# A change to a kernel

A Trainium2 kernel in raw Bass. Each change is traced through the code before it is run; then its result is given, and at the end why.

## The inputs

From the reference program:

~~~python
D_MODEL = 1024
BATCH = 1
SEQ = 1024
DEPTH = 1
DEC_BATCH = 8
DEC_SEQ = 8
PAST_LEN = 2048
PAGE_SIZE = 128
N_HEADS = 8
HEAD_DIM = 64
ATT_WIDTH = N_HEADS * HEAD_DIM
IDX_HEADS = 8
IDX_DIM = 64
TOPK_MAX = 256
Q_BLOCK = 128
HG_HEADS = 4
HG_DK = 128
HG_DV = 128
HG_QK_WIDTH = HG_HEADS * HG_DK
HG_WIDTH = HG_HEADS * HG_DV
HG_CHUNK = 64
PLE_DIM = 256
RMS_EPS = 1e-6
IN_SPLITS = (ATT_WIDTH, ATT_WIDTH, ATT_WIDTH, ATT_WIDTH, IDX_HEADS * IDX_DIM, IDX_DIM, IDX_HEADS, HG_QK_WIDTH, HG_QK_WIDTH, HG_WIDTH, HG_WIDTH, D_MODEL, D_MODEL)
N_IN = sum(IN_SPLITS)
kernel_name = "hybrid_dsa_hgrn2_gated_merge_step"
_drawn_inputs = setup_inputs
def setup_inputs(seed: int = 0) -> dict:
    key = jax.random.key(seed)
    ks = jax.random.split(key, 24)
    n_pages = PAST_LEN // PAGE_SIZE
    n_used = DEC_BATCH * n_pages
    n_phys = n_used + n_used // 4
    def nrm(k, shape, scale):
        return jax.random.normal(k, shape, jnp.float32) * scale
    perm = jax.random.permutation(ks[0], n_phys)
    page_table = perm[:n_used].reshape(DEC_BATCH, n_pages).astype(jnp.int32)
    lb_noise = nrm(ks[1], (DEPTH + 1, HG_QK_WIDTH), 0.3)
    hgrn_lb_logits = lb_noise.at[DEPTH].add(1.0)
    return {
        "x_prompt": nrm(ks[2], (BATCH, SEQ, D_MODEL), 1.0),
        "x_sample": nrm(ks[3], (DEC_BATCH, DEC_SEQ, D_MODEL), 1.0),
        "p_prompt": nrm(ks[4], (DEPTH, BATCH, SEQ, PLE_DIM), 1.0),
        "p_sample": nrm(ks[5], (DEPTH, DEC_BATCH, DEC_SEQ, PLE_DIM), 1.0),
        "cache_k": nrm(ks[6], (DEPTH, n_phys, PAGE_SIZE, N_HEADS, HEAD_DIM), 1.0),
        "cache_v": nrm(ks[7], (DEPTH, n_phys, PAGE_SIZE, N_HEADS, HEAD_DIM), 1.0),
        "cache_kidx": nrm(ks[8], (DEPTH, n_phys, PAGE_SIZE, IDX_DIM), 1.0),
        "state_hgrn": nrm(ks[9], (DEPTH, DEC_BATCH, HG_HEADS, HG_DK, HG_DV), 0.5),
        "page_table": page_table,
        "g_pre": 1.0 + nrm(ks[10], (DEPTH, D_MODEL), 0.05),
        "g_post": 1.0 + nrm(ks[11], (DEPTH, D_MODEL), 0.05),
        "w_in": nrm(ks[12], (DEPTH, D_MODEL, N_IN), D_MODEL ** -0.5),
        "hgrn_lb_logits": hgrn_lb_logits,
        "hgrn_norm_g": 1.0 + nrm(ks[13], (DEPTH, HG_DV), 0.05),
        "w_branch_a": nrm(ks[14], (DEPTH, ATT_WIDTH, D_MODEL), ATT_WIDTH ** -0.5),
        "w_branch_b": nrm(ks[15], (DEPTH, HG_WIDTH, D_MODEL), HG_WIDTH ** -0.5),
        "w_out": nrm(ks[16], (DEPTH, D_MODEL, D_MODEL), D_MODEL ** -0.5),
        "w_ple_gate": nrm(ks[17], (DEPTH, D_MODEL, D_MODEL), D_MODEL ** -0.5),
        "w_ple_proj": nrm(ks[18], (DEPTH, PLE_DIM, D_MODEL), PLE_DIM ** -0.5),
    }
def setup_inputs(seed=0):
    import zlib
    import numpy as np
    out = dict(_drawn_inputs(seed))
    spreads = {}
    factors = {}
    for name, (base, spread) in spreads.items():
        noise = np.random.default_rng([zlib.crc32(name.encode()), seed]).standard_normal(out[name].shape)
        drawn = base * np.exp(spread * noise) if base else spread * noise
        out[name] = jnp.asarray(drawn.astype(out[name].dtype))
    for name, factor in factors.items():
        out[name] = (out[name] * factor).astype(out[name].dtype)
    return out
~~~

## The kernel

This version passes the check below. Parts that the changes do not touch are left out, as marked.

~~~python
import concourse.bass as bass
from concourse import mybir
from contextlib import ExitStack
fp32 = mybir.dt.float32
bf16 = mybir.dt.bfloat16
f32r = mybir.dt.float32r
i32 = mybir.dt.int32
u8 = mybir.dt.uint8
ALU = mybir.AluOpType
ACT = mybir.ActivationFunctionType
AX = mybir.AxisListType
P = 128
D = 1024
KD = D // P
SEQ, BS, TS = 1024, 8, 8
NS = BS * TS
NT = SEQ + NS
QT = SEQ // P
TILES = QT + 1
H, HD = 8, 64
AW = H * HD
HP = AW // P
TOPK = 256
FIRST_SEL = TOPK // P
HH = 4
PAST, PAGE = 2048, 128
NPG = PAST // PAGE
SK = PAST + NS
PLE = 256
EPS = 1e-6
# ... lines 31 to 33 left out
NW = 2
TC = 384
LEVELS = 7
# ... lines 37 to 39 left out
def rows_of(i):
    return P if i < QT else NS
# ... lines 42 to 48 stand in the diff
            assert a + words <= WORDS, a + words
            pad = a % 8
# ... lines 51 to 53 left out
        PS = ctx.enter_context(nc.psum_tensor("PS", [P, 8 * 512], fp32))
        top = [0]
        def take(words):
            a = top[0]
            top[0] += words
            return place_at(a, words)
        ident = take(128)
# ... lines 61 to 63 left out
        levelm = take(1024).bitcast(u8).rearrange("p (l h t) -> p l h t", l=8, h=HH)
# ... lines 65 to 70 left out
        epst = take(1)
        zero = take(1)
        gpre = take(KD)
        hgg = take(1)
        lbl_t = take(8).rearrange("p (r h) -> p r h", r=2)
# ... lines 76 to 84 stand in the diff
            return t[:, :].rearrange("p (k n) -> p k n", k=k)
        take(-top[0] % 16)
        HN = top[0]
        hnT = take(KD * NT).rearrange("p (k t) -> p k t", k=KD)
        hn_lo = rounded("hn_lo", HN, KD, NT)
        Y = top[0]
# ... lines 91 to 96 left out
        W0 = top[0]
        wbuf = [take(KD * WC).rearrange("p (k n) -> p k n", k=KD) for _ in range(NW)]
        Z = top[0]
        moff = [P * i * (i + 1) // 2 for i in range(QT + 1)]
        def at(start):
            place = [start]
            def here(words):
                a = place[0]
                place[0] += words
                return place_at(a, words)
            return here
        xa = at(Z)
        xt = [xa(D) for _ in range(3)]
        sq_junk = xa(D)
        NREL = 3
        xb = at(Z)
# ... lines 113 to 119 stand in the diff
        Wz = xb(BS * NS).rearrange("p (b t) -> p b t", b=BS)
        wis = xb(TILES * H).rearrange("p (i h) -> p i h", i=TILES)
        kiT = xb(NT)
        NGB = 3
        xm = at(Z)
# ... lines 125 to 129 left out
        ZS = Z + 5 * NT + moff[QT] // 2 + SK // 2
# ... lines 131 to 136 left out
        isc_s = xc(SK)
        NJ = QT - FIRST_SEL + 1
        U, XM, CA, TB, AC = [xc(NJ).bitcast(i32) for _ in range(5)]
        CN, RR = xc(NJ), xc(NJ)
        xq = at(ZS + n_isc + SK + 7 * NJ)
        qiT = xq(HP * NT).rearrange("p (k t) -> p k t", k=HP)
        xq = at(ZS + n_isc + SK + 7 * NJ)
# ... lines 144 to 147 left out
        xq = at(ZS)
# ... lines 149 to 153 left out
        Pp = [xe(SEQ) for _ in range(NPP)]
        PTp = [xe(SEQ).rearrange("p (j t) -> p j t", t=P) for _ in range(2)]
        mx, nm, rsum, rinv = [xe(4) for _ in range(4)]
# ... lines 157 to 163 stand in the diff
        NPB = NPG + 1
        PTs = xf(NPB * P).rearrange("p (j t) -> p j t", j=NPB)
        Qz = xf(HP * BS * 32).rearrange("p (k b h q) -> p k b h q", k=HP, b=BS, h=4)
# ... lines 167 to 174 left out
        oT = hq
# ... lines 176 to 182 left out
        xh = at(ZM)
        S0 = [four(xh(C)) for _ in range(2)]
        hvm = [xh(C) for _ in range(2)]
# ... lines 186 to 210 stand in the diff
            for c in range(c0, c0 + n, WC):
                units.append((mat, kc, c, WC))
                for half in range(2):
# ... lines 214 to 253 left out
        seg_unit = {name: slots[a][2] for name, (a, b) in seg.items()}
# ... lines 255 to 258 left out
        def t_parts(n, dst):
            ps = slot_ps(n)
            two = ps[:, 0:1024].rearrange("p (j t) -> p j t", j=2)[:, :, 0:TC]
            return [(two, dst[:, 0:2 * TC].rearrange("p (j t) -> p j t", j=2)),
                    (ps[:, 1024:1024 + NT - 2 * TC], dst[:, 2 * TC:NT])]
        def bank(b, n=1):
            return PS[:, 512 * b:512 * (b + n)]
# ... lines 266 to 300 left out
        def sem(name):
            if name not in made:
                made[name] = ctx.enter_context(nc.semaphore(name))
            return made[name]
# ... lines 305 to 314 left out
        def serial(eng):
            count = {}
            def run(ins, s_):
                count[s_.name] = count.get(s_.name, 0) + 1
                ins.then_inc(s_, 1)
                eng.wait_ge(s_, count[s_.name])
# ... lines 321 to 327 left out
        def _(sp):
            stores = 0
            def store(o, i):
                nonlocal stores
                sp.dma_start(o, i).then_inc(sem("stored"), 16)
# ... lines 333 to 344 left out
            def units_to(n):
                nonlocal nu
                for u in range(nu, min(n, len(units))):
                    mat, kc, c, w = units[u]
                    if u >= NW:
                        sp.wait_ge(*raw_free(u - NW))
                    sp.dma_start(wbuf[u % NW][:, 0:kc, 0:w],
                                 mat[0].rearrange("(k p) n -> p k n", p=P)[:, :, c:c + w])\
                      .then_inc(sem(f"unit_load{u % NW}"), 16)
                nu = max(nu, n)
# ... lines 355 to 367 stand in the diff
                    store(ki_s[0].rearrange("b t d -> (b t) d"), kiN[0:NS, QT, 0:64])
            units_to(seg_unit["gates"] + 1)
            n_silu = 0
            for g, n in enumerate(range(*seg["gates"])):
                kind, _l, u, half, blk = slots[n]
                units_to(u + 2)
                if kind in ("ga", "hg"):
                    n_silu += 1
                    sp.wait_ge(sem("gate_silu"), n_silu)
# ... lines 377 to 388 stand in the diff
            store(v_s[0].rearrange("b t h d -> (b t) (h d)"), VN[0:NS, QT, :])
            sp.wait_ge(sem("att_pv"), NA)
            sp.wait_ge(sem("stored"), 16 * stores)
            sp.wait_ge(sem("hn_whole"), 1)
            def page_load(dst, cache, b, g, s_):
                r = sp.value_load(pt_sb[0:1, b * NPG + g:b * NPG + g + 1], min_val=0, max_val=cache.shape[1] - 1)
                sp.dma_start(dst, cache[0][bass.ds(r, 1), :, :, :].rearrange("a p h d -> p (a h d)"))\
                  .then_inc(s_, 16)
            for kind, b, x in smp_plan:
                if kind == "K":
                    n = b * NPG + x
                    if n >= NKP:
                        sp.wait_ge(sem("kpage_turned"), n - NKP + 1)
                    page_load(kpage[n % NKP], ck, b, x, sem(f"kpage_load{n % NKP}"))
                elif kind == "V":
                    for g in range(NPG):
                        n = b * NPG + g
# ... lines 406 to 412 stand in the diff
            def gates_to(m):
                nonlocal ngl
                for g in range(ngl, min(m, len(back))):
                    if g >= NGL:
                        sp.wait_ge(sem("gate_used"), g - NGL + 1)
                    sp.dma_start(gl[g % NGL], gates_d[back[g]]).then_inc(sem(f"gate_load{g % NGL}"), 16)
                ngl = max(ngl, m)
            units_to(seg_unit["merge"] + NW)
            for b in range(NGB):
                sp.wait_ge(sem(f"gate_stored{b}"), 16 * len(range(b, 2 * HP + 2 * KD, NGB)))
            sp.wait_ge(sem("unit_used"), seg_unit["merge"])
            gates_to(2 * HP)
            sp.wait_ge(sem("hg_state"), QT)
            store(s_p[0, 0].rearrange("h k v -> k h v"), S)
            for b in range(BS):
                sp.wait_ge(sem("hg_state"), QT + b + 1)
# ... lines 429 to 443 stand in the diff
                src = p_p[0, 0, P * i:P * i + P, :] if i < QT else p_s[0].rearrange("b t d -> (b t) d")
                sp.dma_start(ptile[i % 2][0:r, :], src).then_inc(sem(f"out_x{i % 2}"), 16)
            out_load(0)
            out_load(1)
            for i in range(TILES):
# ... lines 449 to 451 left out
                sp.dma_start(dst, yN[i % 2][0:r, :]).then_inc(sem(f"y_stored{i % 2}"), 16)
                if i + 2 < TILES:
                    out_load(i + 2)
            for b in range(2):
                sp.wait_ge(sem(f"y_stored{b}"), 16 * ((TILES + 1 - b) // 2))
                sp.wait_ge(sem(f"state_stored{b}"), 16 * (BS // 2))
            sp.wait_ge(sem("stored"), 16 * stores)
        @block.gpsimd
        def _(pool):
            run = serial(pool)
            s_ = sem("consts")
            run(nc.gpsimd.memset(ident, 0.0), s_)
            run(nc.gpsimd.affine_select(out=ident, in_=ident, compare_op=ALU.not_equal, fill=1.0, base=0,
# ... lines 465 to 471 stand in the diff
            def mask(view, tests):
                run(nc.gpsimd.memset(view, 1.0), s_)
                for base, cm, pattern in tests:
                    run(nc.gpsimd.affine_select(out=view, in_=view, compare_op=ALU.is_ge, fill=0.0, base=base,
                                                pattern=pattern, channel_multiplier=cm), s_)
            run(nc.gpsimd.memset(q_eq, 0.0), s_)
            for d in range(-7, 8):
                run(nc.gpsimd.affine_select(out=q_eq, in_=q_eq, compare_op=ALU.not_equal, fill=1.0, base=8 * d,
                                            pattern=[[-1, NS]], channel_multiplier=1), s_)
# ... lines 481 to 484 left out
            for h in range(2):
                run(nc.gpsimd.affine_select(out=row_of, in_=row_of, compare_op=ALU.not_equal, fill=1.0,
                                            base=-TS * h, pattern=[[-32, HP], [-1, TS]], channel_multiplier=1), s_)
            mask(b_of[0:NS], [(0, 1, [[-8, BS]]), (7, -1, [[8, BS]])])
            mask(rep_h[0:H], [(0, -8, [[1, NS]]), (7, 8, [[-1, NS]])])
            run(nc.gpsimd.memset(sel_b[0:NS], 0.0), s_)
            for h in range(2):
# ... lines 492 to 511 stand in the diff
                for u in range(ns, min(m, SPLIT)):
                    mat, kc, c, w = units[u]
                    pool.wait_ge(sem(f"unit_load{u % NW}"), 16 * (u // NW + 1))
                    if u >= 2:
                        pool.wait_ge(sem("unit_used"), u - 1)
                    hi, lo, raw = w_hi[u % 2][:, 0:kc, 0:w], w_lo[u % 2][:, 0:kc, 0:w], wbuf[u % NW][:, 0:kc, 0:w]
# ... lines 518 to 529 stand in the diff
                                        pattern=[[-1, NS]], channel_multiplier=1), sem("idx_masked"))
            run(nc.gpsimd.affine_select(out=v.rearrange("p (b q) -> p b q", b=BS),
                                        in_=v.rearrange("p (b q) -> p b q", b=BS), compare_op=ALU.is_ge, fill=FLOOR,
                                        base=TS - 1, pattern=[[TS, BS], [0, TS]], channel_multiplier=-1),
                sem("idx_masked"))
            pool.wait_ge(sem("idx_weighed"), 5 * BS)
            for i in range(FIRST_SEL):
                v = mb_p[:, moff[i]:moff[i + 1]]
                run(nc.gpsimd.memset(v, 0.0), s_)
                run(nc.gpsimd.affine_select(out=v, in_=v, compare_op=ALU.is_ge, fill=-BIG, base=P * i,
                                            pattern=[[-1, P * (i + 1)]], channel_multiplier=1),
                    s_ if i < FIRST_SEL - 1 else sem("causal_bias"))
            for g, n in enumerate(range(*seg["gates"])):
                split_to(slots[n][2] + 2)
                if slots[n][0] in ("ga", "hg"):
                    pool.wait_ge(*freed(n))
                    run(nc.gpsimd.tensor_tensor(gb[g % NGB], gb[g % NGB], zt[g % 2], ALU.mult), sem("gate_silu"))
# ... lines 547 to 552 stand in the diff
                    continue
                r = rows_of(i)
                pool.wait_ge(sem("hg_exp"), j + 1)
                if ln >= 2:
                    pool.wait_ge(sem("hg_pairs"), lv_list[ln - 2] + 1)
# ... lines 558 to 568 stand in the diff
                    mat, kc, c, w = units[u]
# ... lines 570 to 572 left out
                    else:
                        pe.wait_ge(sem(f"unit_load{u % NW}"), 16 * (u // NW + 1))
# ... lines 575 to 594 left out
            for i in range(TILES):
# ... lines 596 to 600 left out
                for k in range(KD):
                    last = tr(o[:, k, 0:r], xt[i % 3][0:r, P * k:P * k + P], ident[0:r, 0:r])
# ... lines 603 to 608 stand in the diff
            rn = 0
# ... lines 610 to 627 left out
            for i, c, h in idx_steps:
                o = ring()
                p0, w = 64 * (h % 2), min(512, P * (i + 1) - c)
# ... lines 631 to 634 left out
            def weigh(b, ci, m):
                c, w = chunks_s[ci]
                pe.wait_ge(sem("idx_relu_s"), m + 1)
# ... lines 638 to 648 stand in the diff
                    if ci < 4:
                        pe.wait_ge(sem("kic_kept"), 4 * b + ci + 1)
# ... lines 651 to 661 left out
            pe.wait_ge(sem("idx_sample_kept"), 1)
# ... lines 663 to 678 left out
            def scores(n):
# ... lines 680 to 684 left out
                        pe.wait_ge(sem("topk_bias"), i - FIRST_SEL + 1)
                    else:
                        pe.wait_ge(sem("causal_bias"), 1)
                p0 = 64 * (h % 2)
# ... lines 689 to 705 left out
            def pv(n):
# ... lines 707 to 710 left out
                p0 = 64 * (h % 2)
# ... lines 712 to 725 left out
            pe.wait_ge(sem("topk_bias"), NJ)
# ... lines 727 to 753 left out
                        .then_inc(sem("smp_scores"), 1)
# ... lines 755 to 779 left out
                    mm(ring2()[:, 0:HP * TS], outm, row_of, start=True, stop=True).then_inc(sem("smp_out"), 1)
# ... lines 781 to 856 left out
            pe.wait_ge(sem("hg_out_kept"), TILES)
            pe.wait_ge(sem("hg_state"), QT + BS)
# ... lines 859 to 870 stand in the diff
            pe.wait_ge(sem("out_weights"), 16 * 4)
# ... lines 872 to 913 left out
        def _(act):
# ... lines 915 to 921 stand in the diff
                run(A(hn_hi[:, :, t], hnT[:, :, t], ACT.Copy), sem("hn_high"))
            for i in range(TILES):
# ... lines 924 to 926 left out
                run(A(rs[0:r, i:i + 1], ss[0:r, i:i + 1], ACT.Sqrt, scale=1.0 / D, bias=epst[0:r, :]), sem("x_root"))
# ... lines 928 to 933 left out
            def keep(n):
                kind, layout, u, half, blk = slots[n]
# ... lines 936 to 976 left out
            for b in range(BS):
                for c in range(4):
                    o = ring()
                    if b >= 1 and c == 0:
                        act.wait_ge(sem("idx_weighed"), 5 * b - 1)
                    run(A(kiTc[0:64, 512 * c:512 * c + 512], o[0:64, :], ACT.Copy), ch)
                    run(A(kiTc[64:128, 512 * c:512 * c + 512], o[0:64, :], ACT.Copy), sem("kic_kept"))
                    run(A(stat[0:1, 0:1], zero[0:1, :], ACT.Copy), sem("ring_free"))
                for c, w in chunks_s:
                    o = ring()
                    if m >= NREL:
                        act.wait_ge(sem("idx_weighed"), m - NREL + 1)
                    run(A(rel[m % NREL][0:NS, 0:w], o[0:NS, 0:w], ACT.Relu, scale=HD ** -0.5), sem("idx_relu_s"))
# ... lines 990 to 995 stand in the diff
                if g >= NGB:
# ... lines 997 to 1000 left out
                run(A(d1, p1, ACT.Sigmoid), ch if silu else free_sem["act", n % 2])
                if silu:
                    if g >= 2:
                        act.wait_ge(sem("gate_silu"), g - 1)
                    (p0, d0), (p1, d1) = t_parts(n, zt[g % 2])
                    run(A(d0, p0, ACT.Copy), ch)
# ... lines 1007 to 1014 stand in the diff
                act.wait_ge(sem("k_turned"), i + 1)
                o = bank(6 + i % 2).rearrange("p (k t) -> p k t", k=HP)
                run(A(KT[:, :, P * i:P * i + r], o[:, :, 0:r], ACT.Copy), sem("k_kept"))
            act.wait_ge(sem("stored"), 16 * 4)
# ... lines 1019 to 1024 left out
            for n in range(NA + 3):
                if n < NA:
# ... lines 1027 to 1033 left out
                    run(A(Pp[n % NPP][:, 0:nk], bank(2 * (n % 2), 2)[:, 0:nk], ACT.Exp, bias=nm[:, n % 4:n % 4 + 1],
                          scale=HD ** -0.5, accum_out=rsum[:, n % 4:n % 4 + 1]), sem("att_exp"))
# ... lines 1036 to 1048 left out
                        act.wait_ge(sem("smp_scores"), 5 * b + c - 1 if c >= 2 else 5 * (b - 1) + c + 3)
# ... lines 1050 to 1068 left out
                    act.wait_ge(sem("smp_out"), b + 1)
                    run(A(attT[:, :, SEQ + TS * b:SEQ + TS * b + TS],
                          o[:, 0:HP * TS].rearrange("p (k q) -> p k q", k=HP), ACT.Copy), sem("ring2_free"))
            act.wait_ge(sem("smp_out"), BS)
# ... lines 1073 to 1084 left out
            gated = 0
# ... lines 1086 to 1100 left out
            for j, (i, kind) in enumerate(jobs):
# ... lines 1102 to 1105 left out
                if kind == "start":
# ... lines 1107 to 1109 left out
                    run(A(el[:, :, 0:1] if i < QT else el, last, ACT.Exp), sem("hg_el_ready"))
                if kind == "end":
                    act.wait_ge(sem("hg_kd_turned"), i + 1)
                    if i >= 1:
                        act.wait_ge(sem("hg_update"), i)
                    run(A(KdN[0:r, :, :], four(bank(7))[0:r, :, :], ACT.Copy), sem("hg_kd_kept"))
            act.wait_ge(sem("hg_out_kept"), TILES)
            act.wait_ge(sem("hg_state"), QT + BS)
            for h in range(HH):
# ... lines 1119 to 1137 stand in the diff
                act.wait_ge(sem("out_hturned"), i + 1)
                o = bank(2, 2).rearrange("p (k t) -> p k t", k=KD)
                run(A(hT[:, :, 0:r], o[:, :, 0:r], ACT.Copy), sem("out_hkept"))
# ... lines 1141 to 1143 left out
                run(A(sgo[0:r, :], bank(4, 2)[0:r, :], ACT.Sigmoid), sem("out_sig"))
        @block.vector
        def _(dve):
# ... lines 1147 to 1152 stand in the diff
                t = slice(P * i, P * i + rows_of(i))
                dve.wait_ge(sem("hn_high"), i + 1)
# ... lines 1155 to 1182 left out
            for h in range(H):
                p0 = 64 * (h % 2)
# ... lines 1185 to 1188 left out
            for b in range(BS):
                run(V.tensor_copy(Wz[0:NS, b, TS * b:TS * b + TS], Wm[0:NS, TS * b:TS * b + TS]),
                    ch if b < BS - 1 else sem("idx_spread"))
            for m, (i, c, h) in enumerate(idx_steps):
# ... lines 1193 to 1196 left out
                if h == 0:
                    run(V.tensor_scalar(dst, src, wis[:, i, 0:1], None, ALU.mult), sem("idx_summed"))
# ... lines 1199 to 1229 stand in the diff
                run(V.tensor_scalar(eq, v, t, None, ALU.is_equal), ch)
                run(V.tensor_tensor_scan(cs, ones[0:r, 0:1].broadcast_to([r, w]), eq, 0.0, ALU.mult, ALU.add), ch)
                run(V.scalar_tensor_tensor(out=eq, in0=cs, scalar=RR[0:r, j:j + 1], in1=eq, op0=ALU.is_le,
                                           op1=ALU.mult), ch)
                run(V.scalar_tensor_tensor(out=eq, in0=v, scalar=t, in1=eq, op0=ALU.is_gt, op1=ALU.add), ch)
# ... lines 1235 to 1240 stand in the diff
                    nk, q = P * (i + 1), n % 4
                    dve.wait_ge(sem("att_scores"), n + 1)
                    run(V.tensor_reduce(mx[:, q:q + 1], bank(2 * (n % 2), 2)[:, 0:nk], AX.X, ALU.max), ch)
                    run(V.tensor_scalar(nm[:, q:q + 1], mx[:, q:q + 1], -HD ** -0.5, None, ALU.mult), sem("att_max"))
# ... lines 1245 to 1260 left out
            for h in range(H):
                p0 = 64 * (h % 2)
# ... lines 1263 to 1267 left out
                    dve.wait_ge(sem("smp_scores"), 5 * b + x + 1)
# ... lines 1269 to 1279 left out
                        dve.wait_ge(sem("smp_out"), b)
# ... lines 1281 to 1283 left out
            gated = 0
# ... lines 1285 to 1303 left out
                run(V.tensor_tensor(attT[:, k, :], attT[:, k, :], gl[k % NGL], ALU.mult), sem("gated"))
                run(V.memset(stat[0:1, 1:2], 0.0), sem("gate_used"))
            def diff(j):
# ... lines 1307 to 1315 left out
                if kind == "end":
                    blk = P if i < QT else TS
# ... lines 1318 to 1322 left out
                half, blk = 1 << kind, 2 << kind
# ... lines 1324 to 1328 left out
            def scale(j):
# ... lines 1330 to 1390 left out
            for j, (i, kind) in enumerate(jobs):
# ... lines 1392 to 1394 left out
                if kind == "start":
                    run(V.memset(stat[0:1, 3:4], 0.0), sem("hg_el"))
# ... lines 1397 to 1402 left out
                if last:
                    collect(i, kind)
# ... lines 1405 to 1419 stand in the diff
                dve.wait_ge(*filled(n))
                g_parts = t_parts(n, gl[g % NGL])
                for j, (p_, d_) in enumerate(t_parts(n, mixT[:, blk, :] if kind == "ya" else mt)):
                    run(V.tensor_tensor(d_, p_, g_parts[j][1], ALU.mult), free_sem["dve", n % 2] if j else ch)
                if kind == "yb":
                    run(V.tensor_tensor(mixT[:, blk, :], mixT[:, blk, :], mt, ALU.add), ch)
                run(V.memset(stat[0:1, 1:2], 0.0), sem("gate_used"))
                run(V.memset(stat[0:1, 1:2], 0.0), sem("merged"))
# ... lines 1428 to 1435 stand in the diff
                dve.wait_ge(sem(f"out_x{i % 2}"), 32 * (i // 2 + 1))
                run(V.tensor_tensor(hn, hn, xr[i % 2][0:r, :], ALU.add), sem("out_h"))
# ... lines 1438 to 1442 left out
                run(V.tensor_tensor(y, y, hn, ALU.add), sem("out_y"))
# ... lines 1444 to 1464 left out
~~~

## The check

Each version is built for the chip and then run in the instruction-level simulator with its race detector on. The run must end, and the outputs must be finite and agree with the reference within bounds. A version can fail by a data race, a semaphore race, a deadlock, NaN or inf, wrong values, a read of memory that it has not written, or a refusal by the build. The simulator fills memory that was never written with NaN and refuses most reads of bytes that still belong to an earlier tile. The race detector takes semaphore waits and drains, with what follows from them, as order. Queue order serves between TensorE's matmuls and transposes, except in the row-tile case below; on another engine it does not order a compute instruction's write after an earlier compute instruction's read, whatever the distance. It also counts as data races, when nothing orders them, two engines on one PSUM bank and 32-partition quadrant, reads included; two matmuls from different row tiles of one tiling mode into one bank and quadrant; and two Pool instructions in which different Q7 cores both read or both write the same 16 partitions, the cores being counted from each operand's start partition. A wait on an engine's compute instruction covers its earlier compute instructions. Most reads of SBUF or PSUM bytes last written under another tensor's name are refused, padding included.

## Change 1, to the kernel above

~~~diff
--- before.py
+++ after.py
@@ -42,7 +42,7 @@
 def hybrid_layer(nc, x_p, x_s, p_p, p_s, ck, cv, cki, st, pt, g_pre, g_post, w_in, lbl, hg_g, w_a, w_b, w_o,
                  w_pg, w_pp, y_p, y_s, k_p, v_p, ki_p, s_p, k_s, v_s, ki_s, s_s):
     with ExitStack() as ctx:
-        WORDS = 53100
+        WORDS = 53210
         base = -(-nc.sbuf_base // 64) * 64
         places = []
         def place_at(a, words):
@@ -76,9 +76,10 @@
         lb = take(HH)
         omlb = take(HH)
         pt_sb = take(NPG * BS).bitcast(i32)
-        ss = take(TILES * 2)
+        ss = take(TILES)
         rs = take(TILES * 2)
-        stat = take(16)
+        stat = take(5)
+        neg_half = take(1)
         lm_f = take(P)
         def rounded(name, start, k, n):
             t = nc.alloc_sbuf_tensor_at(name, [P, k * n], f32r, offset=base + 4 * start)
@@ -113,7 +114,8 @@
         rel = [xb(512) for _ in range(NREL)]
         kiTc = xb(PAST)
         kiN = xb(TILES * KIW).rearrange("p (i n) -> p i n", i=TILES)
-        pgi = [xb(NPG * 64).rearrange("p (g d) -> p g d", g=NPG) for _ in range(2)]
+        NPI = 2
+        pgi = [xb(NPG * 64).rearrange("p (g d) -> p g d", g=NPG) for _ in range(NPI)]
         Qiz = xb(BS * H * TS).rearrange("p (b h q) -> p b h q", b=BS, h=H)
         wT = xb(NS)
         Wm = xb(NS)
@@ -157,7 +159,7 @@
         assert 5 * SEQ + 16 <= W0 - YW
         xf = at(Y)
         KTb = [xf(HP * 512).rearrange("p (k t) -> p k t", k=HP) for _ in range(2)]
-        NKP, NVP = 6, 6
+        NKP, NVP = 6, 12
         kpage = [xf(AW) for _ in range(NKP)]
         vpage = [xf(AW) for _ in range(NVP)]
         Psm = xf(SK)
@@ -186,25 +188,27 @@
         S1 = [four(xh(C)) for _ in range(2)]
         xs_ = at(Y + 2 * HH * NT)
         sg = [xs_(NT) for _ in range(2)]
-        gt = xs_(NT)
-        NGL = 4
-        xn = at(HN)
-        gl = [xn(NT) for _ in range(NGL)]
-        mt = xn(NT)
+        gt = [xs_(NT) for _ in range(2)]
+        NGL = 3
+        xn = at(ZS + HP * NT + TILES * AW)
+        gl = [xn(NT), xn(NT), at(Z + HP * NT)(NT)]
         mixT = at(ZS)(KD * NT).rearrange("p (k t) -> p k t", k=KD)
-        xo = at(Y)
+        xo = at(Y + HH * NT)
         wo = xo(KD * D).rearrange("p (k n) -> p k n", k=KD)
+        mt = xo(NT)
         wpp = xo(2 * D).rearrange("p (k n) -> p k n", k=2)
         gpost = xo(D)
-        ptile = [xo(PLE) for _ in range(2)]
-        pT = xo(PLE).rearrange("p (k t) -> p k t", k=2)
-        sgo = xo(D)
-        hT = xo(D).rearrange("p (k t) -> p k t", k=KD)
         wpg = hnT[:, :, 0:D]
-        xr, hN, yN = [[xo(D) for _ in range(2)] for _ in range(3)]
-        gjunk = xo(D)
-        gss, grt, gri = [xo(TILES) for _ in range(3)]
-        assert Y + KD * D + 15 * D <= ZS
+        xp = at(Y)
+        sgo, gjunk = xp(D), xp(D)
+        hT = xp(D).rearrange("p (k t) -> p k t", k=KD)
+        ptile = [xp(PLE) for _ in range(2)]
+        pT = xp(PLE).rearrange("p (k t) -> p k t", k=2)
+        gss, gri = xp(TILES), xp(TILES)
+        assert Y + HH * NT + KD * D + NT + 3 * D <= W0 and 3 * D + 3 * PLE + 2 * TILES <= HH * NT
+        xq = at(W0)
+        xr, hN = [[xq(D) for _ in range(2)] for _ in range(2)]
+        yN = [at(Z + b * D)(D) for b in range(2)]
         units = []
         slots = []
         def t_slots(name, mat, kc, c0, n, b0=0):
@@ -355,13 +359,14 @@
             units_to(3)
             sp.wait_ge(sem("small_load"), 16 * 5)
             for b in range(BS):
-                if b >= 2:
-                    sp.wait_ge(sem("kic_kept"), 4 * (b - 1))
                 for g in range(NPG):
+                    if b >= NPI and g % 4 == 0:
+                        sp.wait_ge(sem("kic_kept"), 4 * (b - NPI) + g // 4 + 1)
                     r = sp.value_load(pt_sb[0:1, b * NPG + g:b * NPG + g + 1], min_val=0, max_val=cki.shape[1] - 1)
-                    sp.dma_start(pgi[b % 2][:, g, :], cki[0][bass.ds(r, 1), :, :].rearrange("a p d -> p (a d)"))\
-                      .then_inc(sem(f"idx_pages{b % 2}"), 16)
-                if b == 1:
+                    sp.dma_start(pgi[b % NPI][:, g, :], cki[0][bass.ds(r, 1), :, :].rearrange("a p d -> p (a d)"))\
+                      .then_inc(sem(f"idx_pages{b % NPI}"), 16)
+                if b == NPI - 1:
+                    units_to(seg_unit["gates"] + 1)
                     sp.wait_ge(*freed(0))
                     sp.wait_ge(*freed(1))
                     store(ki_p[0, 0].rearrange("(i p) d -> p i d", p=P), kiN[:, 0:QT, 0:64])
@@ -377,12 +382,12 @@
                 else:
                     sp.wait_ge(*freed(n))
                 sp.dma_start(gates_d[gate_base[kind] + blk], gb[g % NGB]).then_inc(sem(f"gate_stored{g % NGB}"), 16)
-            units_to(seg_unit["v"])
+            units_to(seg_unit["hgrn"])
             for n in (seg["qk"][1] - 1, seg["qk"][1] - 2):
                 sp.wait_ge(*freed(n))
             store(k_p[0, 0].rearrange("(i p) h d -> p i (h d)", p=P), KN[:, 0:QT, :])
             store(k_s[0].rearrange("b t h d -> (b t) (h d)"), KN[0:NS, QT, :])
-            units_to(seg_unit["hgrn"] + NW)
+            units_to(seg_unit["hgrn"] + 1)
             for n in (seg["v"][1] - 1, seg["v"][1] - 2):
                 sp.wait_ge(*freed(n))
             store(v_p[0, 0].rearrange("(i p) h d -> p i (h d)", p=P), VN[:, 0:QT, :])
@@ -406,7 +411,8 @@
                         if n >= NVP:
                             sp.wait_ge(sem("vpage_used"), n - NVP + 1)
                         page_load(vpage[n % NVP], cv, b, g, sem(f"vpage_load{n % NVP}"))
-            sp.wait_ge(sem("smp_scores"), 5 * BS)
+            sp.wait_ge(sem("smp_out"), BS)
+            units_to(seg_unit["hgrn"] + 2)
             for b in range(2):
                 sp.dma_start(S0[b], st[0, b].rearrange("h k v -> k h v")).then_inc(sem(f"state_load{b}"), 16)
             ngl = 0
@@ -429,15 +435,17 @@
                 sp.dma_start(s_s[0, b].rearrange("h k v -> k h v"), S1[b % 2]).then_inc(sem(f"state_stored{b % 2}"), 16)
                 if b + 2 < BS:
                     sp.dma_start(S0[b % 2], st[0, b + 2].rearrange("h k v -> k h v")).then_inc(sem(f"state_load{b % 2}"), 16)
+            sp.wait_ge(sem("gated"), 2 * HP)
+            sp.wait_ge(sem("stored"), 16 * stores)
+            early = {2: [(w_o, wo)], 4: [(w_pg, wpg)], 6: [(w_pp, wpp)]}
             for m in range(2 * HP, len(back)):
                 gates_to(m + 1)
                 units_to(slots[seg["merge"][0] + m - 2 * HP][2] + 1)
-            units_to(len(units))
+                for i_, o_ in early.get(m - 2 * HP, []):
+                    sp.dma_start(o_, i_[0].rearrange("(k p) n -> p k n", p=P)).then_inc(sem("out_weights"), 16)
+            sp.dma_start(gpost, g_post[0:1, :].broadcast_to([P, D])).then_inc(sem("out_weights"), 16)
             sp.wait_ge(sem("merged"), 2 * KD)
             sp.wait_ge(sem("unit_used"), len(units))
-            for i_, o_ in ((w_o, wo), (w_pg, wpg), (w_pp, wpp)):
-                sp.dma_start(o_, i_[0].rearrange("(k p) n -> p k n", p=P)).then_inc(sem("out_weights"), 16)
-            sp.dma_start(gpost, g_post[0:1, :].broadcast_to([P, D])).then_inc(sem("out_weights"), 16)
             def out_load(i):
                 r = rows_of(i)
                 sp.dma_start(xr[i % 2][0:r, :], x_rows(i)).then_inc(sem(f"out_x{i % 2}"), 16)
@@ -465,7 +473,9 @@
                                         pattern=[[-1, P]], channel_multiplier=1), s_)
             run(nc.gpsimd.tensor_copy(identb, ident), s_)
             run(nc.gpsimd.memset(ones, 1.0), s_)
-            run(nc.gpsimd.memset(epst, EPS), s_)
+            run(nc.gpsimd.memset(zero, 0.0), s_)
+            run(nc.gpsimd.memset(neg_half, -0.5), s_)
+            run(nc.gpsimd.memset(epst, EPS), sem("first_consts"))
             run(nc.gpsimd.memset(chunk_keep, 1.0), s_)
             run(nc.gpsimd.memset(chunk_keep[:, 0:SEQ].rearrange("p (i t) -> p i t", t=P)[:, :, 0:1], 0.0), s_)
             run(nc.gpsimd.memset(chunk_keep[:, SEQ:NT].rearrange("p (i t) -> p i t", t=TS)[:, :, 0:1], 0.0), s_)
@@ -492,20 +502,7 @@
                 run(nc.gpsimd.affine_select(out=sel_b[0:NS, :, :, h, :], in_=sel_b[0:NS, :, :, h, :],
                                             compare_op=ALU.not_equal, fill=1.0, base=0,
                                             pattern=[[-TS, BS], [0, HP], [-1, TS]], channel_multiplier=1), s_)
-            for l in range(LEVELS):
-                half, blk = 1 << l, 2 << l
-                m = lm_f.rearrange("p (n b) -> p n b", b=blk)
-                run(nc.gpsimd.memset(lm_f, 0.0), s_)
-                right = m[:, :, half:blk]
-                run(nc.gpsimd.memset(right, 1.0), s_)
-                nb = P // blk
-                run(nc.gpsimd.affine_select(out=right, in_=right, compare_op=ALU.is_ge, fill=0.0, base=0,
-                                            pattern=[[-blk, nb], [0, half]], channel_multiplier=1), s_)
-                run(nc.gpsimd.affine_select(out=right, in_=right, compare_op=ALU.is_ge, fill=0.0, base=half - 1,
-                                            pattern=[[blk, nb], [0, half]], channel_multiplier=-1), s_)
-                for h in range(HH):
-                    run(nc.gpsimd.tensor_copy(levelm[:, l, h, :], lm_f), s_)
-            run(nc.gpsimd.memset(zero, 0.0), sem("consts_done"))
+            run(nc.gpsimd.memset(stat[0:1, 4:5], 0.0), sem("consts_done"))
             ns = 0
             def split_to(m):
                 nonlocal ns
@@ -518,12 +515,13 @@
                     run(nc.gpsimd.tensor_copy(hi, raw), s_)
                     run(nc.gpsimd.tensor_tensor(lo, raw, hi.bitcast(fp32), ALU.subtract), sem("w_split"))
                 ns = max(ns, m)
-            split_to(seg_unit["gates"] + 1)
+            split_to(seg_unit["gates"])
             for n, i in enumerate(sel_tiles):
                 pool.wait_ge(sem("idx_summed"), sum(s__[0] <= i for s__ in idx_steps))
                 v = isc_p[:, ioff[i] + P * i:ioff[i] + P * (i + 1)]
                 run(nc.gpsimd.affine_select(out=v, in_=v, compare_op=ALU.is_ge, fill=FLOOR, base=0,
                                             pattern=[[-1, P]], channel_multiplier=1), sem("idx_masked"))
+            split_to(seg_unit["gates"] + 1)
             pool.wait_ge(sem("idx_sample_kept"), 1)
             v = isc_s[0:NS, PAST:SK]
             run(nc.gpsimd.affine_select(out=v, in_=v, compare_op=ALU.is_ge, fill=FLOOR, base=0,
@@ -547,6 +545,20 @@
             split_to(SPLIT)
             pool.wait_ge(sem("unit_used"), SPLIT)
             run(nc.gpsimd.tensor_tensor(hnT, hn_hi.bitcast(fp32), hn_lo.bitcast(fp32), ALU.add), sem("hn_whole"))
+            for l in range(LEVELS):
+                half, blk = 1 << l, 2 << l
+                m = lm_f.rearrange("p (n b) -> p n b", b=blk)
+                run(nc.gpsimd.memset(lm_f, 0.0), s_)
+                right = m[:, :, half:blk]
+                run(nc.gpsimd.memset(right, 1.0), s_)
+                nb = P // blk
+                run(nc.gpsimd.affine_select(out=right, in_=right, compare_op=ALU.is_ge, fill=0.0, base=0,
+                                            pattern=[[-blk, nb], [0, half]], channel_multiplier=1), s_)
+                run(nc.gpsimd.affine_select(out=right, in_=right, compare_op=ALU.is_ge, fill=0.0, base=half - 1,
+                                            pattern=[[blk, nb], [0, half]], channel_multiplier=-1), s_)
+                for h in range(HH):
+                    run(nc.gpsimd.tensor_copy(levelm[:, l, h, :], lm_f), s_)
+            run(nc.gpsimd.memset(stat[0:1, 4:5], 0.0), sem("halvings_done"))
             ln = 0
             for j, (i, kind) in enumerate(jobs):
                 if kind in ("end", "start"):
@@ -558,11 +570,21 @@
                 run(nc.gpsimd.tensor_tensor(Ks[ln % 2][:, :, 0:r], hk[:, :, P * i:P * i + r], Et[j % 2][:, :, 0:r],
                                             ALU.mult), sem("hg_keys"))
                 ln += 1
+            for h in range(HH):
+                pool.wait_ge(sem("hn_mean"), h + 1)
+                run(nc.gpsimd.tensor_tensor(gt[h % 2], gt[h % 2], neg_half.broadcast_to([P, NT]), ALU.pow),
+                    sem("hn_rescale"))
+            for i in range(TILES):
+                r = rows_of(i)
+                pool.wait_ge(sem("out_mean"), i + 1)
+                m = gss[0:r, i:i + 1]
+                run(nc.gpsimd.tensor_scalar(m, m, EPS, None, ALU.add), s_)
+                run(nc.gpsimd.tensor_tensor(gri[0:r, i:i + 1], m, neg_half[0:r, :], ALU.pow), sem("out_rescale"))
         @block.tensor
         def _(pe):
             mm = nc.tensor.matmul
             tr = nc.tensor.transpose
-            pe.wait_ge(sem("consts_done"), 1)
+            pe.wait_ge(sem("first_consts"), 1)
             def do_slots(name):
                 for n in range(*seg[name]):
                     kind, layout, u, half, blk = slots[n]
@@ -603,6 +625,7 @@
                 last.then_inc(sem("x_turned"), 1)
             pe.wait_ge(sem("hn_kept"), TILES)
             pe.wait_ge(sem("hn_split"), TILES)
+            pe.wait_ge(sem("consts_done"), 1)
             do_slots("idx")
             for n in range(seg["idx"][1] - 2, seg["idx"][1]):
                 pe.wait_ge(*freed(n))
@@ -638,11 +661,11 @@
                 mm(PS[0:NS, c:c + w], Wz[0:NS, b, :], rel[m % NREL][0:NS, 0:w], start=b == 0, stop=b == BS - 1)\
                     .then_inc(sem("idx_weighed"), 1)
             for b in range(BS):
-                pe.wait_ge(sem(f"idx_pages{b % 2}"), 16 * NPG * (b // 2 + 1))
+                pe.wait_ge(sem(f"idx_pages{b % NPI}"), 16 * NPG * (b // NPI + 1))
                 for c in range(4):
                     o = ring()
                     for j in range(4):
-                        last = tr(o[0:64, P * j:P * j + P], pgi[b % 2][:, 4 * c + j, :], ident)
+                        last = tr(o[0:64, P * j:P * j + P], pgi[b % NPI][:, 4 * c + j, :], ident)
                     last.then_inc(sem("ring_full"), 1)
                 for ci, (c, w) in enumerate(chunks_s):
                     o = ring()
@@ -859,12 +882,12 @@
             for h in range(HH):
                 pe.wait_ge(sem("hn_squares"), h + 1)
                 if h >= 2:
-                    pe.wait_ge(sem("hn_root"), h - 1)
+                    pe.wait_ge(sem("hn_mean"), h - 1)
                 o = slot_ps(h)
                 for j, (t0, tn) in enumerate(T_CHUNKS):
                     last = mm(o[:, 512 * j:512 * j + tn], ones, sg[h % 2][:, t0:t0 + tn], start=True, stop=True)
                 last.then_inc(sem("hn_sum"), 1)
-            pe.wait_ge(sem("hn_root"), HH)
+            pe.wait_ge(sem("hn_mean"), HH)
             pe.wait_ge(sem("gated"), 2 * HP)
             do_slots("merge")
             pe.wait_ge(sem("merged"), 2 * KD)
@@ -915,7 +938,7 @@
             run = serial(act)
             A = nc.scalar.activation
             ch = sem("act_step")
-            act.wait_ge(sem("consts_done"), 1)
+            act.wait_ge(sem("first_consts"), 1)
             def hn_high(i):
                 t = slice(P * i, P * i + rows_of(i))
                 act.wait_ge(sem("hn_kept"), i + 1)
@@ -990,6 +1013,7 @@
                     run(A(stat[0:1, 0:1], zero[0:1, :], ACT.Copy), sem("ring_free"))
                     m += 1
             act.wait_ge(sem("idx_weighed"), 5 * BS)
+            run(A(isc_s[0:NS, :], PS[0:NS, 0:SK], ACT.Copy), sem("idx_sample_kept"))
             act.wait_ge(sem("stored"), 16 * 2)
             for g, n in enumerate(range(*seg["gates"])):
                 act.wait_ge(*filled(n))
@@ -1007,8 +1031,9 @@
                     run(A(d1, p1, ACT.Copy), free_sem["act", n % 2])
             for b in range(NGB):
                 act.wait_ge(sem(f"gate_stored{b}"), 16 * len(range(b, 2 * HP + 2 * KD, NGB)))
-            act.wait_ge(sem("topk_bias"), NJ)
             for n in range(*seg["qk"]):
+                if slots[n][0] == "k":
+                    act.wait_ge(sem("topk_bias"), NJ)
                 keep(n)
             for i in range(TILES):
                 r = rows_of(i)
@@ -1119,19 +1144,13 @@
                 if h >= 2:
                     act.wait_ge(sem("hn_sum"), h - 1)
                 run(A(sg[h % 2], oT[:, h, :], ACT.Square), sem("hn_squares"))
-                act.wait_ge(sem("hn_sum"), h + 1)
-                if h >= 1:
-                    act.wait_ge(sem("hn_done"), h)
-                (p0, d0), (p1, d1) = t_parts(h, gt)
-                run(A(d0, p0, ACT.Sqrt, scale=1.0 / P, bias=epst), ch)
-                run(A(d1, p1, ACT.Sqrt, scale=1.0 / P, bias=epst), sem("hn_root"))
             for i in range(TILES):
                 r = rows_of(i)
                 act.wait_ge(sem("out_u"), i + 1)
                 if i == 0:
                     act.wait_ge(sem("out_weights"), 64)
-                run(A(gjunk[0:r, :], bank(0, 2)[0:r, :], ACT.Square, accum_out=gss[0:r, i:i + 1]), ch)
-                run(A(grt[0:r, i:i + 1], gss[0:r, i:i + 1], ACT.Sqrt, scale=1.0 / D, bias=epst[0:r, :]), sem("out_root"))
+                run(A(gjunk[0:r, :], bank(0, 2)[0:r, :], ACT.Square, scale=D ** -0.5,
+                      accum_out=gss[0:r, i:i + 1]), sem("out_mean"))
                 act.wait_ge(sem("out_pturned"), i + 1)
                 o = bank(4).rearrange("p (k t) -> p k t", k=4)
                 run(A(pT[:, :, 0:r], o[:, 0:2, 0:r], ACT.Copy), sem("out_pkept"))
@@ -1147,6 +1166,7 @@
             run = serial(dve)
             V = nc.vector
             ch = sem("dve_step")
+            dve.wait_ge(sem("consts_done"), 1)
             dve.wait_ge(sem("small_load"), 16 * 5)
             run(V.tensor_tensor(lb, lbl_t[:, 0, :], lbl_t[:, 1, :], ALU.subtract), sem("lb_diff"))
             def hn_low(i):
@@ -1199,31 +1219,33 @@
                 else:
                     run(V.scalar_tensor_tensor(out=dst, in0=src, scalar=wis[:, i, h:h + 1], in1=dst, op0=ALU.mult,
                                                op1=ALU.add), sem("idx_summed"))
-            dve.wait_ge(sem("idx_weighed"), 5 * BS)
-            run(V.tensor_copy(isc_s[0:NS, :], PS[0:NS, 0:SK]), sem("idx_sample_kept"))
-            dve.wait_ge(sem("idx_masked"), NJ + 1)
             views = [isc_p[:, ioff[i]:ioff[i] + P * (i + 1)] for i in sel_tiles] + [isc_s[0:NS, :]]
-            def count(op, thr):
-                for j, v in enumerate(views):
+            def count(js, op, thr):
+                for j in js:
+                    v = views[j]
                     r = v.shape[0]
                     t = 0.0 if thr is None else thr.bitcast(fp32)[0:r, j:j + 1]
                     run(V.tensor_scalar(junk[0:r, 0:v.shape[1]], v, t, None, op, ALU.add,
                                         accum_out=CN[0:r, j:j + 1]), ch)
-            run(V.memset(CN, 0.0), ch)
-            run(V.memset(U, 0), ch)
-            count(ALU.is_ge, None)
-            run(V.tensor_scalar(AC, CN, TOPK - 0.5, None, ALU.is_lt), ch)
-            run(V.tensor_scalar(XM, AC, 31, 31, ALU.logical_shift_left, ALU.arith_shift_right), ch)
-            for bit in range(30, -1, -1):
-                run(V.tensor_scalar(CA, U, 1 << bit, None, ALU.bitwise_or), ch)
-                run(V.tensor_tensor(TB, CA, XM, ALU.bitwise_xor), ch)
-                count(ALU.is_ge, TB)
-                run(V.tensor_scalar(AC, CN, TOPK - 0.5, None, ALU.is_ge), ch)
-                run(V.copy_predicated(U, AC, CA), ch)
-            run(V.tensor_tensor(TB, U, XM, ALU.bitwise_xor), ch)
-            count(ALU.is_gt, TB)
-            run(V.tensor_scalar(RR, CN, -1.0, float(TOPK), ALU.mult, ALU.add), ch)
-            for j, v in enumerate(views):
+            def top_k(js):
+                g = slice(js[0], js[-1] + 1)
+                cn, u, ca, tb, ac, xm, rr = [a[:, g] for a in (CN, U, CA, TB, AC, XM, RR)]
+                run(V.memset(cn, 0.0), ch)
+                run(V.memset(u, 0), ch)
+                count(js, ALU.is_ge, None)
+                run(V.tensor_scalar(ac, cn, TOPK - 0.5, None, ALU.is_lt), ch)
+                run(V.tensor_scalar(xm, ac, 31, 31, ALU.logical_shift_left, ALU.arith_shift_right), ch)
+                for bit in range(30, -1, -1):
+                    run(V.tensor_scalar(ca, u, 1 << bit, None, ALU.bitwise_or), ch)
+                    run(V.tensor_tensor(tb, ca, xm, ALU.bitwise_xor), ch)
+                    count(js, ALU.is_ge, TB)
+                    run(V.tensor_scalar(ac, cn, TOPK - 0.5, None, ALU.is_ge), ch)
+                    run(V.copy_predicated(u, ac, ca), ch)
+                run(V.tensor_tensor(tb, u, xm, ALU.bitwise_xor), ch)
+                count(js, ALU.is_gt, TB)
+                run(V.tensor_scalar(rr, cn, -1.0, float(TOPK), ALU.mult, ALU.add), ch)
+            def bias(j):
+                v = views[j]
                 r, w = v.shape
                 t = TB.bitcast(fp32)[0:r, j:j + 1]
                 eq, cs = junk[0:r, 0:w], cums[0:r, 0:w]
@@ -1235,6 +1257,14 @@
                 i = FIRST_SEL + j
                 dst = mb_p[:, moff[i]:moff[i + 1]] if i < QT else mb_s[0:NS, :]
                 run(V.tensor_scalar(dst, eq, -1.0, BIG, ALU.add, ALU.mult), sem("topk_bias"))
+            dve.wait_ge(sem("idx_masked"), NJ - 1)
+            top_k(list(range(NJ - 1)))
+            dve.wait_ge(sem("idx_weighed"), 5 * BS)
+            for j in range(NJ - 1):
+                bias(j)
+            dve.wait_ge(sem("idx_masked"), NJ + 1)
+            top_k([NJ - 1])
+            bias(NJ - 1)
             for n in range(NA + 2):
                 if n < NA:
                     i, h = att_steps[n]
@@ -1405,15 +1435,22 @@
                     finish(i)
                     if j + 1 < len(jobs):
                         diff(j + 1)
-            for h in range(HH):
-                dve.wait_ge(sem("hn_root"), h + 1)
-                run(V.reciprocal(gt, gt), ch)
-                run(V.scalar_tensor_tensor(out=oT[:, h, :], in0=oT[:, h, :], scalar=hgg, in1=gt, op0=ALU.mult,
-                                               op1=ALU.mult), sem("hn_done"))
+            def norm(h):
+                dve.wait_ge(sem("hn_rescale"), h + 1)
+                run(V.scalar_tensor_tensor(out=oT[:, h, :], in0=oT[:, h, :], scalar=hgg, in1=gt[h % 2], op0=ALU.mult,
+                                           op1=ALU.mult), ch)
                 g = HP + h
                 dve.wait_ge(sem(f"gate_load{g % NGL}"), 16 * (g // NGL + 1))
                 run(V.tensor_tensor(oT[:, h, :], oT[:, h, :], gl[g % NGL], ALU.mult), sem("gated"))
                 run(V.memset(stat[0:1, 1:2], 0.0), sem("gate_used"))
+            for h in range(HH):
+                dve.wait_ge(sem("hn_sum"), h + 1)
+                (p0, d0), (p1, d1) = t_parts(h, gt[h % 2])
+                run(V.tensor_scalar(d0, p0, 1.0 / P, EPS, ALU.mult, ALU.add), ch)
+                run(V.tensor_scalar(d1, p1, 1.0 / P, EPS, ALU.mult, ALU.add), sem("hn_mean"))
+                if h >= 1:
+                    norm(h - 1)
+            norm(HH - 1)
             for g, n in enumerate(range(*seg["merge"]), 2 * HP):
                 kind, _l, _u, half, blk = slots[n]
                 dve.wait_ge(sem(f"gate_load{g % NGL}"), 16 * (g // NGL + 1))
@@ -1428,8 +1465,7 @@
             dve.wait_ge(sem("out_weights"), 64)
             for i in range(TILES):
                 r = rows_of(i)
-                dve.wait_ge(sem("out_root"), i + 1)
-                run(V.reciprocal(gri[0:r, i:i + 1], grt[0:r, i:i + 1]), ch)
+                dve.wait_ge(sem("out_rescale"), i + 1)
                 hn = hN[i % 2][0:r, :]
                 run(V.scalar_tensor_tensor(out=hn, in0=bank(0, 2)[0:r, :], scalar=gri[0:r, i:i + 1],
                                            in1=gpost[0:r, :], op0=ALU.mult, op1=ALU.mult), sem("out_scaled"))
~~~

### Trace

Step 1. The hunks in order.
- `WORDS` goes 53100 to 53210; `ss` shrinks to 9 words, `stat` to 5, `neg_half` is new.
- `NPI = 2` names the `pgi` depth. `NVP` goes 6 to 12.
- `gt` becomes two buffers. `NGL` goes 4 to 3, with `gl` moved from HN to ZS+HP*NT+TILES*AW and Z+HP*NT. `mt`, `wo`, `wpp`, `gpost`, `xr`, `hN`, `yN` and the small output tiles move.
- SP: index page loads wait per four pages; `units_to` limits change; `S0` loads wait on `smp_out`; output weights load during the merge.
- Pool: `first_consts` splits the constants, `levelm` is built after `hn_whole`, and pow steps `hn_rescale` and `out_rescale` are added.
- PE: waits on `first_consts`, `consts_done`, `hn_mean`.
- ACT: it now copies `isc_s`; its Sqrt steps in the head norm and the output go; the `topk_bias` wait moves to the k slots; the Square carries a scale.
- DVE: a `consts_done` wait, top-k in two groups, mean steps into `gt`, and `norm(h)` one step late.

Step 2. Small constants. Is `zero` written before ACT uses it? `memset(zero, 0.0)` now precedes `memset(epst, EPS), sem("first_consts")`, and `run` waits after every Pool instruction. ACT's `first_consts` wait therefore covers it. `stat` has indices 0 to 4, and the new Pool writes take `stat[0:1, 4:5]`, which is inside.

Step 3. `levelm` now comes late, and nothing printed waits on `halvings_done`. Can a consumer run ahead of it? The halving products need `Ks`, written by the Pool multiply with `sem("hg_keys")`, later on the same queue than the build. A consumer of the pair scores reaches them through `hg_keys` and `hg_pairs`, so those waits carry the order. The lines that read `levelm` are left out.

Step 4. Index pages. For b=2, g=0 SP waits `kic_kept` >= 4*0+0+1 = 1, which is the transpose of pages 0 to 3 of b=0. For g=12 it waits 4. For b=7, g=12 it waits 4*5+3+1 = 24, the last chunk of b=5. PE's load wait is 16*16*(b//2+1), as before. Each overwritten group of four pages has been turned and copied, so slot reuse is ordered.

Step 5. Top-k. NJ = 8-2+1 = 7, so six prompt tiles and the sample. DVE waits `idx_masked` >= 6; Pool gives six from the tile loop, then two for the sample, making 8 = NJ+1. The Pool sample masks wait on `idx_sample_kept`, which ACT increments after `idx_weighed` 5*BS. ACT does not depend on DVE's top-k there. DVE waits `idx_weighed` before the first `bias`, so `junk`, `cums` and mask writes follow the weighing. The slice `js[0]:js[-1]+1` is 0:6, then 6:7, while `count` indexes the full `TB` and `CN` by j. These agree.

Step 6. Mean and root. `d0 = p/128 + EPS`, then Pool raises it to -0.5, which equals the old reciprocal of a square root. `hn_rescale` h+1 gates `norm(h)`. For h=2, DVE writes `gt[0]` after `norm(0)` and `norm(1)` have run in the two preceding trips, so its reader is finished. In the output, Square with scale D**-0.5 sums to the mean; Pool adds EPS and raises to -0.5. Pool touches only SBUF there, as it must, since the Trainium skill on PSUM gives GpSimd no access.

Step 7. Gate ring, now three deep. `gates_to` says `if g >= NGL: sp.wait_ge(sem("gate_used"), g - NGL + 1)`. The call before the state stores is unchanged: `gates_to(2 * HP)`, with HP = 512/128 = 4, so g runs 0 to 7.
- g=0,1,2: no wait.
- g=3: waits `gate_used` >= 1.
- g=6: waits >= 4.
- g=7: waits >= 7-3+1 = 5.
With NGL = 4 the g=7 wait was for 4.

Step 8. Who supplies `gate_used` 5? The attention gating, `attT[:, k, :]` times `gl[k % NGL]`, increments once per k. `attT` has HP blocks, and the norm side starts with `g = HP + h`, so this supplies 4. The fifth is in `norm(0)`. `norm(0)` is called in the trip h=1 of the final loop, after the whole `jobs` loop and after `hn_sum` 2.

Step 9. Can `hn_sum` arrive while SP stands at g=7? PE waits `pe.wait_ge(sem("hg_state"), QT + BS)` before the head sums, and ACT waits for the same 8+8 = 16 before `hn_squares`. So all eight sample states must be updated first.
SP has issued only `S0[0]` and `S0[1]`. The loads of `st[0, b + 2]` stand after `gates_to(2 * HP)`, in the loop that waits `hg_state` QT+b+1. The states for b = 2 to 7 thus are not in SBUF. The same loop also issues the stores that release `S1[b % 2]`, through `state_stored`.
The DVE or PE lines that wait on `state_load` and `state_stored` are left out. A sound order needs b=2 to wait for the second load of slot 0, since otherwise it would use the b=0 state.

Step 10. The cycle: SP waits for `gate_used` 5, from `norm(0)`; `norm(0)` waits for `hn_sum`; PE waits for `hg_state` 16; the state of b=2 waits for a load that SP issues only after its wait. No other engine issues `state_load`. Is another `gate_used` increment printed? Only the merge has one, and that is later still. The printed lines do not break the cycle.

Step 11. Remaining places. `gl[0]` starts at ZS+4352+4608 = ZS+8960, beyond `mixT`'s end at ZS+8704, and `gl[2]` covers Z+4352 to Z+5440, below ZS = Z+8800. These do not overlap each other. What else lives there in the recurrence is left out.
The sample area is larger by 6*512 = 3072 words and may reach into a `wbuf` slot. The limits `units_to(seg_unit["hgrn"] + 1)` and then, after `smp_out`, `+ 2` keep one raw slot unloaded until then, which fits such an overlap. Which slot it is cannot be formed from the printed lines.
The early `wo`, `wpg` and `wpp` loads follow `gated` 8 and the `merge` start; `wpg` lies on `hnT`, whose hgrn readers are covered by `unit_used` up to `seg_unit["merge"]`. They come after the stop in step 10.

Step 12. The finding of steps 7 to 10 holds on every schedule, because it rests on counts alone. A race in the enlarged page area would come earlier but is only a possibility. The forecast is that the run stalls with SP at the eighth gate load.

Verdict before the run: it deadlocks (chance of passing: 4 in 100).

### Result

The version deadlocked.

~~~text
DeadlockException: Deadlock detected!
simulate(): machine quiescent with 23 timeline(s) still parked — deadlock:
  Core 0: DVE waits for SP, SP waits for DVE.
  Core 0: DVE is stuck at I-22485 (TensorScalarPtr, kernel.py:1400): state_stored0 (Sem151) is 0 and must be >= 16. SP I-6012 (DMACopy, kernel.py:435) would add 16, but comes 2 instructions after I-6008, where SP is stuck; 3 more instructions would add to it.
  Core 0: SP is stuck at I-6008 (DMACopy, kernel.py:424): gate_used (Sem149) is 4 and must be >= 5. DVE I-22582 (Memset, kernel.py:1445) would add 1, but comes 54 instructions after I-22485, where DVE is stuck; 19 more instructions would add to it.
  Core 0: PL is stuck at I-6822 (TensorTensor, kernel.py:575): hn_mean (Sem173) is 0 and must be >= 1. DVE I-22569 (TensorScalarPtr, kernel.py:1450) would add 1, but comes 46 instructions after I-22485, where DVE 
~~~

## Trying a fix

Steps 7 to 10 found it: SP stands at `gates_to(2 * HP)` with `gate_used` 4 of 5, and DVE at `state_stored0` 0 of 16, raised only by SP's later store. `NGL = 3` set it off; the eighth gate load must follow the state loop.

~~~diff
--- before.py
+++ after.py
@@ -428,5 +428,5 @@
                 sp.wait_ge(sem(f"gate_stored{b}"), 16 * len(range(b, 2 * HP + 2 * KD, NGB)))
             sp.wait_ge(sem("unit_used"), seg_unit["merge"])
-            gates_to(2 * HP)
+            gates_to(HP + NGL)
             sp.wait_ge(sem("hg_state"), QT)
             store(s_p[0, 0].rearrange("h k v -> k h v"), S)
@@ -436,4 +436,5 @@
                 if b + 2 < BS:
                     sp.dma_start(S0[b % 2], st[0, b + 2].rearrange("h k v -> k h v")).then_inc(sem(f"state_load{b % 2}"), 16)
+            gates_to(2 * HP)
             sp.wait_ge(sem("gated"), 2 * HP)
             sp.wait_ge(sem("stored"), 16 * stores)
~~~

Before the states, g now ends at 6, whose wait for `gate_used` 4 is already met. The loop can then store and reload states. Load 7 afterwards waits for `norm(0)`, which needs only gate 4, and comes before `norm(3)`. The first merge gate needs 6, also met. The risk is a hidden fault in the never reached tail: the moved output buffers, early weights or pow steps. The printed orders there hold, so a pass is likely. Chance of passing: 82 in 100.

The patched version passed the check.

The run confirms that the cycle is gone and that the moved output buffers and pow steps pass; a chip was not used. The patch cures the fault, and gives up only issuing load 7 ahead of the states. "must follow the state loop" is too strong: SP's last state reload is in trip b=5, and only stores follow, so load 7 could likely stand after that trip; the waits on those stores are left out.

## Why change 1 failed

The rule is that a wait which only later work on the blocked chain can meet deadlocks; it is the message's own reading of SP and DVE. Before the change `NGL = 4` protected the same `gates_to(2 * HP)`: the wait for g = 7 was 7 - 4 + 1 = 4, which the four attention gatings met.

The waits are real semaphore waits in the code, and the Trainium skill on debugging hangs lists unsatisfiable semaphore waits as a cause, so a chip would hang too (not run).

The trace in hindsight. The forecast of the trace was right, decided by steps 7 to 10. Step 6 is false in "after `norm(0)` and `norm(1)` have run in the two preceding trips": `norm(1)` runs in trip h=2, after the write to `gt[0]`. Only `norm(0)` was needed, so its conclusion stands. Step 5 is false in saying that the `junk` writes follow the weighing: `top_k(list(range(NJ - 1)))` calls `count`, which writes `junk`, before DVE waits for `idx_weighed` 5*BS. The writes of `bias` do follow that wait. The place of `junk` is left out, so the printed lines do not show whether its early write is safe; the patched version passed with it. Step 10 closed the cycle through the `state_load` of b=2; the message shows DVE parked on `state_stored0`, whose store step 9 had also named. Both rested on left-out wait lines. The page-area race of step 11 was a doubt; the patched version leaves those lines alone and passed, which speaks against it.

To carry over. When a buffer ring is made shallower, recount every prefetch that runs ahead of other duties on the same queue: its last wait must be met by releases that do not depend on instructions queued behind it.
